# A change to a kernel

A Trainium2 kernel in raw Bass. Each change is traced through the code before it is run; then its result is given, and at the end why.

## The inputs

From the reference program:

~~~python
D_MODEL = 1024
BATCH = 1
SEQ = 512
DEPTH = 4
N_MIXERS = 3
N_FOX_LAYERS = (DEPTH + 2) // 3
N_GLA_LAYERS = (DEPTH + 1) // 3
N_GDN_LAYERS = DEPTH // 3
RMS_EPS = 1e-6
FOX_HEADS = 8
FOX_HEAD_DIM = D_MODEL // FOX_HEADS
FOX_WIDTH = FOX_HEADS * FOX_HEAD_DIM
FOX_BLOCK = 128
FOX_FGATE_BIAS = 3.0
FOX_IN_DIM = 4 * FOX_WIDTH + FOX_HEADS
GLA_HEADS = 4
GLA_KEY_DIM = D_MODEL // 2 // GLA_HEADS
GLA_VAL_DIM = D_MODEL // GLA_HEADS
GLA_WIDTH = GLA_HEADS * GLA_VAL_DIM
GLA_RANK = 16
GLA_TAU = 16.0
GLA_CHUNK = 64
GLA_IN_DIM = 2 * GLA_HEADS * GLA_KEY_DIM + 2 * GLA_WIDTH + GLA_RANK
GDN_QK_HEADS = 4
GDN_V_HEADS = 8
GDN_HEAD_DIM = D_MODEL // GDN_V_HEADS
GDN_WIDTH = GDN_V_HEADS * GDN_HEAD_DIM
GDN_CONV = 4
GDN_CHUNK = 64
GDN_CONV_DIM = 2 * GDN_QK_HEADS * GDN_HEAD_DIM + GDN_WIDTH
GDN_IN_DIM = GDN_CONV_DIM + GDN_WIDTH + 2 * GDN_V_HEADS
DEPTH_2 = 2
CHUNK = 64
Q_BLOCK = 128
N_MIXERS_2 = 2
ATTN_HEADS = 8
ATTN_HEAD_DIM = 64
ROPE_DIM = ATTN_HEAD_DIM // 4
def setup_inputs(seed=0):
    out = dict(first_inputs(seed))
    for name, value in second_inputs(seed + 1).items():
        if name != "x":
            out[name + "_2"] = value
    return out
def setup_inputs(seed=0):
    import zlib
    import numpy as np
    out = dict(_drawn_inputs(seed))
    spreads = {}
    factors = {'fox_q_gain': 8.0,
     'fox_k_gain': 8.0,
     'gla_o_gain': 3.705,
     'gdn_o_gain': 5.068,
     'attn_lambda_q1_2': 171.264,
     'attn_lambda_q2_2': 8.0,
     'attn_lambda_k2_2': 8.0,
     'attn_subln_g_2': 126.862,
     'attn_lambda_k1_2': 8.0}
    for name, (base, spread) in spreads.items():
        noise = np.random.default_rng([zlib.crc32(name.encode()), seed]).standard_normal(out[name].shape)
        drawn = base * np.exp(spread * noise) if base else spread * noise
        out[name] = jnp.asarray(drawn.astype(out[name].dtype))
    for name, factor in factors.items():
        out[name] = (out[name] * factor).astype(out[name].dtype)
    return out
~~~

## The kernel

This version passes the check below. Parts that the changes do not touch are left out, as marked.

~~~python
from contextlib import ExitStack
import concourse.bass as bass
import numpy as np
from concourse import mybir
F32 = mybir.dt.float32
F32R = mybir.dt.float32r
BF16 = mybir.dt.bfloat16
ALU = mybir.AluOpType
ACT = mybir.ActivationFunctionType
AX = mybir.AxisListType.X
P = 128
SEQ = 512
D = 1024
TT = SEQ // P
KT = D // P
COLS = 512
HALF = 4
D_FF = 2816
FT = D_FF // P
FOX_HEADS = 8
GLA_HEADS = 4
GLA_RANK = 16
GDN_QK = 4
GDN_V = 8
ATTN_HEADS = 8
CHUNK = 64
# ... lines 27 to 62 left out
def plan(layers):
# ... lines 64 to 66 left out
    def stage(kind, pairs=0, panels=0, full=0, filled=0, act=0, dve=0, gated=0,
              small=0, loads=0, rms=0, roots=0, squares=0, norms=0, **more):
        st = dict(kind=kind, panels=panels, n_full=full, n_act=act, n_dve=dve, **{k: at[k] for k in at if k != "mixer"})
# ... lines 70 to 72 left out
        before = stages[-1] if stages else None
# ... lines 74 to 82 left out
    def fill(norm, which=0):
        stage("fill", filled=8, dve=8, norm=norm, which=which, rms=int(norm == "rms"),
              roots=TT * (norm != "plain"))
    def loads(n):
        if n < len(layers) and layers[n] in PREP_LOADS:
            stage("loads", layer_kind=layers[n], layer=layers[:n].count(layers[n]), loads=PREP_LOADS[layers[n]])
    def project(weights, layer, col, panels, rows, by, to, gated=0, sides=()):
        stage("project", pairs=panels, panels=panels, full=3 * panels, weights=weights, layer=layer, col=col,
              rows=rows, by=by, to=to, sides=sides, nth_layer=n_fox if weights.startswith("fox") else 0, act=4 * panels * (by == "act"), dve=4 * panels * (by == "dve"), gated=gated,
              keep=ALPHA if weights in ("attn_w_o_2", "conv_w_out_2") else 1.0)
    n_fox = n_ffn = 0
    loads(0)
    for n, name in enumerate(layers):
        if name == "fox":
# ... lines 97 to 103 stand in the diff
            loads(n + 1)
            project("fox_w_out", n_fox, 0, 2, True, "dve", "residual")
            n_fox += 1
        if name == "gla":
            fill("rms", n)
            stage("prep", layer_kind="gla", layer=0, small=1)
            project("gla_w_in", 0, 2 * D, 2, False, "act", "silu D", sides=(None, "gla logits"))
            project("gla_w_in", 0, 0, 2, False, "dve", "A", sides=("gla gate 0", "gla gate 1"))
            project("gla_w_in", 0, D, 2, True, "dve", "C", sides=("gla gate 2", "gla gate 3"))
            stage("gla", gated=KT, squares=8, norms=1, roots=1)
            loads(n + 1)
            project("gla_w_out", 0, 0, 2, True, "dve", "residual")
# ... lines 116 to 122 stand in the diff
            project("gdn_w_out", 0, 0, 2, True, "dve", "residual")
        if name == "attn":
            fill("plain")
            stage("prep", layer_kind="attn", layer=0)
            project("attn_w_qkv_2", 0, 0, 2, False, "dve", "rotary A")
            project("attn_w_qkv_2", 0, D, 2, False, "dve", "rotary B")
            project("attn_w_qkv_2", 0, 2 * D, 2, True, "act", "copy C")
            stage("attn", gated=KT, squares=8, norms=1, roots=1)
            project("attn_w_o_2", 0, 0, 2, True, "dve", "residual")
            fill("ln1", n_ffn)
# ... lines 133 to 149 left out
def six_mixer_stack(nc, t, out):
# ... lines 151 to 153 left out
    with ctx:
        base = -(-nc.sbuf_base // 64) * 64
        KB = 1024
        def sb(name, offset_kb, shape, dt=F32):
            return nc.alloc_sbuf_tensor_at(name, shape, dt, offset=base + int(offset_kb * KB))
# ... lines 159 to 162 left out
        xt_hi = sb("xt_high", 64, [P, KT, SEQ], F32R)
        xt_lo = sb("xt_low", 80, [P, KT, SEQ], F32R)
        buf_a = sb("A", 96, [P, 8, SEQ])
        buf_b = sb("B", 112, [P, 8, SEQ])
        buf_c = sb("C", 128, [P, 8, SEQ])
        buf_d = sb("D", 144, [P, 8, SEQ])
# ... lines 169 to 177 left out
        norm_b = sb("norm_bias_rows", 196, [P, D])
        C0 = 200
        N_CONSTS = 8
        ident = sb("identity", C0, [P, P])
        ones = sb("ones", C0 + .5, [P, P])
        tri = sb("triangle", C0 + 1, [P, P])
        chunk_tri = sb("chunk_triangle", C0 + 1.5, [P, P])
        ident_b = sb("identity_bf16", C0 + 2, [P, P], BF16)
        mask_b = sb("causal_mask", C0 + 2.25, [P, P], BF16)
        mask2_b = sb("chunk_mask", C0 + 2.5, [P, P], BF16)
# ... lines 188 to 199 stand in the diff
        k_n = sb("k_normalised", 68, [P, 2, SEQ])
        squares = sb("squares", 72, [P, 2, SEQ])
        probs = sb("probs", 76, [P, 2, SEQ])
        probs_t = sb("probs_transposed", 80, [P, 2, TT, SEQ])
        pair_probs = sb("pair_probs", 64, [P, 2, 2, SEQ])
        rotary = sb("rotary_tables", 192, [P, 2, SEQ])
        rotary_in = sb("rotary_source", 196, [P, SEQ])
        rotary_sin = sb("rotary_shuffled", 198, [P, SEQ])
        lam_rows = sb("lambda_vectors", C0 + 5.375, [P, 4, 64])
        lam_work = sb("lambda_work", C0 + 6.375, [P, 64])
        low_rank = sb("gate_low_rank", 160, [P, SEQ])
# ... lines 211 to 233 left out
        small = sb("gate_columns", 197.5, [P, 8, 32])
# ... lines 235 to 242 left out
        bank = [ctx.enter_context(nc.psum_tensor(f"bank{n}", [P, SEQ], F32)) for n in range(8)]
# ... lines 244 to 252 left out
        dve_freed = sem("banks_freed_by_dve")
# ... lines 254 to 259 left out
        dve_step = sem("dve_own_step")
        act_step = sem("act_own_step")
        pool_step = sem("pool_own_step")
        consts = sem("constants_ready")
# ... lines 264 to 266 left out
        h_high = sem("hidden_high_done")
        h_low = sem("hidden_low_done")
        stored = sem("stored")
        mixer_loaded = sem("mixer_vectors_loaded")
        small_split = sem("small_weights_split")
        small_full = sem("small_logits_full")
        squares_done = sem("squares_done")
        squares_used = sem("squares_used")
        root_in = sem("root_wanted")
# ... lines 276 to 291 stand in the diff
            "state", "out_full", "out_free")}
        def solved(eng, g, tt, n, also=("act", "dve")):
            for name, steps in (("act", ACT_STEPS), ("dve", DVE_STEPS)):
                if n in steps and name in also:
                    eng.wait_ge(solve[name][g], len(steps) * tt + steps.index(n) + 1)
        def small_columns(name, layer, c0, n):
            return s_raw[:, :, 0:n], t[name][layer].rearrange("(kt p) n -> p kt n", p=P)[:, :, c0:c0 + n]
        def column(ap):
            return ap.rearrange("(p a) -> p a", a=1)
        def across(ap, times=1):
            return bass.AP(tensor=ap.tensor, offset=ap.offset, ap=[[0, P], [0, times]] + [list(d) for d in ap.ap])
        def prep_loads(st):
            kind, layer = st["layer_kind"], st["layer"]
            if kind == "fox":
# ... lines 306 to 312 stand in the diff
                        (cols[:, 4:6], t["gla_o_gain"][0].rearrange("(n p) -> p n", p=P))]
            if kind == "attn":
                return [(rotary[:, m], t["rotary"][m]) for m in range(2)] + [
                    (lam_rows[:, m:m + 1], across(t[f"attn_lambda_{n}_2"][0]))
                    for m, n in enumerate(("q1", "k1", "q2", "k2"))] + [(cols[:, 0:1], column(t["attn_subln_g_2"][0]))]
            if kind == "conv":
                return [(cols[:, 8 * k:8 * k + 8], t["conv_w_2"][0][k].rearrange("(n p) -> p n", p=P))
                        for k in range(3)]
            if kind == "gdn":
                return [small_columns("gdn_w_in", 0, 3 * D, 2 * GDN_V)] + [
# ... lines 323 to 332 left out
        def wait_all(eng, *needs):
# ... lines 334 to 336 left out
            eng.wait_ge(consts, N_CONSTS)
# ... lines 338 to 346 left out
        def _(sp):
            for tt in range(TT):
                sp.dma_start(x[:, tt], t["x"][0, tt * P:tt * P + P]).then_inc(x_loaded[tt], 16)
            def load_slot(pair, odd, parts):
                if not (isinstance(pair, int) and pair == 0):
                    sp.wait_ge(w_split, 2 * pair - 1 + odd)
                for dst, src in parts:
                    sp.dma_start(raw[:, odd][dst], src).then_inc(w_loaded[odd], 16)
# ... lines 355 to 396 left out
        def _(pool):
            pool.memset(ident[:], 0.0).then_inc(pool_step, 1)
            pool.memset(mask_b[:], 0.0).then_inc(pool_step, 1)
            pool.memset(mask2_b[:], 0.0).then_inc(pool_step, 1)
            pool.memset(tri[:], 1.0).then_inc(pool_step, 1)
            pool.memset(pick[:], 0.0).then_inc(pool_step, 1)
            pool.memset(ones[:], 1.0).then_inc(consts, 1)
            pool.wait_ge(pool_step, 5)
            pool.affine_select(out=ident[:], in_=ident[:], compare_op=ALU.not_equal, fill=1.0, base=0,
                               pattern=[[-1, P]], channel_multiplier=1).then_inc(consts, 1)
            pool.affine_select(out=mask_b[:], in_=mask_b[:], compare_op=ALU.is_ge, fill=NEG, base=0,
                               pattern=[[-1, P]], channel_multiplier=1).then_inc(consts, 1)
            pool.affine_select(out=mask2_b[0:CHUNK], in_=mask2_b[0:CHUNK], compare_op=ALU.is_ge, fill=NEG,
                               base=CHUNK - 1, pattern=[[-1, P]], channel_multiplier=0).then_inc(consts, 1)
            pool.affine_select(out=tri[:], in_=tri[:], compare_op=ALU.is_ge, fill=0.0, base=0,
                               pattern=[[1, P]], channel_multiplier=-1).then_inc(consts, 1)
            pool.wait_ge(consts, 5)
            pool.tensor_copy(ident_b[:], ident[:]).then_inc(consts, 1)
            pool.memset(pick[:, 15:16], 1.0).then_inc(consts, 1)
            pool.tensor_copy(chunk_tri[:], tri[:]).then_inc(pool_step, 1)
            pool.wait_ge(pool_step, 6)
            pool.memset(chunk_tri[0:CHUNK, CHUNK:], 0.0).then_inc(consts, 1)
            def split(pair, odd):
                pool.wait_ge(w_high, 2 * pair + odd + 1)
                pool.tensor_tensor(w_lo[:, odd], raw[:, odd], w_hi[:, odd].bitcast(F32), ALU.subtract)\
                    .then_inc(w_split, 1)
# ... lines 423 to 428 left out
        def _(pe):
            pe.wait_ge(consts, N_CONSTS)
            def all_free(st):
                for s, n in ((act_freed, st["act"]), (dve_freed, st["dve"])):
                    if n:
                        pe.wait_ge(s, n)
            def three(out_ap, left, right, first, last):
                lh, ll = left
                rh, rl = right
                pe.matmul(out_ap, lh, rh, start=first, stop=False)
                pe.matmul(out_ap, lh, rl, start=False, stop=False)
                return pe.matmul(out_ap, ll, rh, start=False, stop=last)
# ... lines 441 to 466 stand in the diff
                    pe.matmul(last[:], up_rows[0:GLA_RANK, h * P:h * P + P], low_rank[0:GLA_RANK],
                              start=True, stop=True).then_inc(gla["gates"], 1)
                    return {3: (gla["abs"], h + 1)}
                if name == "gdn sums":
                    columns = bank[4 * four + 2]
                    pe.wait_ge(gdn["g"], 1)
                    pe.matmul(columns[:, 0:32], chunk_tri[:], small[:, 0], start=True, stop=True)
                    pe.matmul(columns[:, 32:64], same_chunk, small[:, 0], start=True, stop=True)
                    for tt in range(TT):
                        ins = pe.matmul(last[0:GDN_V, tt * P:tt * P + P], small[:, 0, tt * GDN_V:(tt + 1) * GDN_V],
                                        chunk_tri[:], start=True, stop=True)
                    ins.then_inc(gdn["sums"], 1)
                    return {2: (gdn["columns"], 1)}
            def panel(pair, four, hi, lo, rows, wait_set, begin=dict, halves=1):
                n = SEQ // halves
                for half in range(halves):
                    tokens = slice(half * n, half * n + n)
                    for odd in range(2):
# ... lines 485 to 488 left out
                        for b in range(4):
                            if b in taken:
                                pe.wait_ge(*taken[b])
                            for k in range(HALF):
                                kt = HALF * odd + k
# ... lines 494 to 501 left out
            def panels(st, hi, lo, rows):
# ... lines 503 to 525 left out
                def one(j, four):
                    sides = st.get("sides", ())
# ... lines 528 to 530 left out
                    panel(st["pair"] + j, four, hi, lo, rows, lambda odd, half: set_is_free(j, odd, half), begin,
                          2 if filled and isinstance(j, int) and j == 0 else 1)
                one(0, 0)
                one(1, 1)
                if n == 4:
                    one(2, 0)
                    one(3, 1)
                elif n > 4:
                    with pe.Fori(1, n // 2) as i:
                        for j in range(2):
# ... lines 541 to 553 stand in the diff
                    pe.wait_ge(squares_done, st["squares"] + base + k + 1)
                    ins = pe.matmul(dst[0:n_rows], pick[:, 15 - row:15 - row + n_rows], squares[:, k % 2],
                                    start=k == 0, stop=k == len(rows) - 1)
                    ins.then_inc(squares_used, 1)
            def spread(st, n, counter, freed, n_rows, dst):
                if n >= 4:
                    pe.wait_ge(gated_raw, st["gated"] + freed(n))
                pe.matmul(dst[:], selector[0:n_rows, n], norm_r[0:n_rows], start=True, stop=True).then_inc(counter, 1)
            for st in stages:
                kind, nth = st["kind"], st["nth"]
                if kind == "fill":
                    all_free(st)
                    src = xn if st["norm"] == "rms" else x
                    for tt in range(TT):
                        pe.wait_ge(rows_ready, TT * nth + tt + 1)
                        for g in range(2):
                            for k in range(4):
                                kt = 4 * g + k
# ... lines 572 to 581 left out
                if kind == "ffn_down":
                    for chunk in range(2):
                        four = (1 + chunk) % 2
                        for slot in range(6):
# ... lines 586 to 595 left out
                            if chunk == 0:
                                pe.wait_ge(h_low, FT * nth + k0 + n)
# ... lines 598 to 606 left out
                if kind == "fox":
                    all_free(st)
                    pe.wait_ge(fox["consts"], nth + 1)
                    def spread_norms(h):
                        if h:
                            pe.wait_ge(fox["qk_ready"], 16 * nth + 2 * h)
                        for m in range(2):
                            pe.matmul(bank[m][:], selector[0:16, 8 * m + h], norm_r[0:16], start=True, stop=True)\
                                .then_inc(fox["norm_full"], 1)
                    def scores(n):
                        h, i = divmod(n, TT)
                        pe.wait_ge(fox["qk_ready"], 16 * nth + 2 * h + 2)
                        if n >= 3:
                            pe.wait_ge(fox["exps"], 32 * nth + n - 2)
                        dst, keys = bank[2 + n % 3], (i + 1) * P
# ... lines 622 to 624 left out
                        pe.matmul(dst[:, i * P:keys], ident_b[:], mask_b[:], start=False, stop=True)\
                            .then_inc(fox["scores"], 1)
                    def turn(n):
                        h, i = divmod(n, TT)
                        pe.wait_ge(fox["normed"], 32 * nth + n + 1)
                        if n >= 2:
                            pe.wait_ge(fox["turned_used"], 32 * nth + n - 1)
# ... lines 632 to 634 left out
                        ins.then_inc(fox["turned"], 1)
                    def weigh(h):
                        pe.wait_ge(fox["turned_used"], 32 * nth + TT * (h + 1))
# ... lines 638 to 643 left out
                    pe.wait_ge(fox["cum_rows"], nth + 1)
# ... lines 645 to 659 left out
                if kind == "attn":
                    all_free(st)
                    def pair_scores(n):
                        h, i = divmod(n, TT)
                        if n >= 3:
                            pe.wait_ge(diff["exps"], 2 * n - 4)
                        keys = (i + 1) * P
                        for c in range(2):
                            dst, rows = bank[2 * (n % 3) + c], slice(CHUNK * c, CHUNK * c + CHUNK)
                            pe.matmul(dst[:, 0:keys], buf_a[rows, h, i * P:i * P + P], buf_b[rows, h, 0:keys],
                                      start=True, stop=False)
                            pe.matmul(dst[:, i * P:keys], ident_b[:], mask2_b[:], start=False, stop=True)\
                                .then_inc(diff["scores"], 1)
                    def turn_pair(n):
# ... lines 674 to 680 left out
                        ins.then_inc(diff["turned"], 1)
# ... lines 682 to 704 left out
                if kind == "gla":
                    all_free(st)
                    pe.wait_ge(gla["keys"], GLA_HEADS)
                    for tt in range(TT):
                        if tt >= 2:
                            pe.wait_ge(gla["keys_rows"], tt - 1)
# ... lines 711 to 713 left out
                        ins.then_inc(gla["keys_turned"], 1)
# ... lines 715 to 722 left out
                    pe.wait_ge(gla["keys_rows"], TT)
                    for tt in range(TT):
# ... lines 725 to 735 left out
                        for half in range(2):
                            c = 2 * tt + half
                            rows = slice(CHUNK * half, CHUNK * half + CHUNK)
# ... lines 739 to 762 left out
                if kind == "gdn":
                    all_free(st)
                    pe.wait_ge(gdn["silu"], 16)
                    norm_sums(st, list(range(8)), 8, bank[1])
                    pe.wait_ge(rows_r, st["norms"] + 1)
                    for n in range(8):
                        if n >= 2:
                            pe.wait_ge(gdn["qk_ready"], n - 1)
                        pe.matmul(bank[4 + n % 2][:], selector[0:8, n], norm_r[0:8], start=True, stop=True)\
                            .then_inc(gdn["spread"], 1)
                    pe.wait_ge(gdn["qk_ready"], 8)
                    for tt in range(TT):
                        if tt >= 2:
                            pe.wait_ge(gdn["keys_rows"], tt - 1)
# ... lines 777 to 779 left out
                        ins.then_inc(gdn["keys_full"], 1)
# ... lines 781 to 788 left out
                    pe.wait_ge(gdn["factors"], 1)
# ... lines 790 to 862 left out
                    def read_state(c, g):
                        tt, rows = c // 2, slice(CHUNK * (c % 2), CHUNK * (c % 2) + CHUNK)
# ... lines 865 to 880 left out
                    def write_state(c, g):
                        tt, rows = c // 2, slice(CHUNK * (c % 2), CHUNK * (c % 2) + CHUNK)
# ... lines 883 to 907 left out
        def _(act):
            steps = [0]
            def link(ins):
                steps[0] += 1
                ins.then_inc(act_step, 1)
                act.wait_ge(act_step, steps[0])
            def load_norm(norm, which):
                vectors = [(norm_w, "norm_w")] if norm == "rms" else [(norm_w, norm + "_g_2"), (norm_b, norm + "_b_2")]
                for dst, name in vectors:
                    act.dma_start(dst[:], across(t[name][which])).then_inc(rows_loaded, 16)
            def load_vectors(st):
                if st["gated"]:
                    act.wait_ge(gated_low, st["gated"])
                for dst, src in prep_loads(st):
                    with nc.allow_non_contiguous_dma(reason="a few kilobytes of small vectors"):
                        act.dma_start(dst, src).then_inc(mixer_loaded, 16)
# ... lines 924 to 945 left out
                    act.activation(o, src, ACT.Square).then_inc(squares_done, 1)
            def behind(st, n):
                if st["to"] == "gate G":
                    high(st, n)
                else:
                    act.wait_ge(dve_freed, st["dve"] + n + 1)
                    dst = buf_a[:, n] if n < 8 else buf_b[:, n - 8]
                    act.activation(dst, dst, ACT.Silu).then_inc(gdn["silu"], 1)
            def side(st, name):
# ... lines 955 to 962 stand in the diff
                    link(act.activation(gate_abs[:, h % 2], gate_abs[:, h % 2], ACT.Exp, scale=-1.0))
                    act.activation(gate_abs[:, h % 2], gate_abs[:, h % 2], ACT.Ln, bias=1.0).then_inc(gla["log"], 1)
                    act.wait_ge(gla["sums"], h + 1)
                    act.activation(decayed[:, h], gate_log[:, h % 2], ACT.Exp, scale=1 / 16.0)\
# ... lines 967 to 973 stand in the diff
                    act.activation(vec[:, 0:32], vec[:, 0:32], ACT.Exp).then_inc(gdn["logs"], 1)
                    act.activation(small[:, 5], small[:, 5], ACT.Sigmoid).then_inc(gdn["logs"], 1)
                if name == "gdn sums":
                    act.wait_ge(gdn["columns"], 1)
                    act.activation(small[:, 4], small[:, 2], ACT.Exp).then_inc(gdn["exps"], 1)
                    act.activation(small[:, 3], small[:, 3], ACT.Exp).then_inc(gdn["exps"], 1)
            for odd in range(2):
                weights_high(0, odd)
            for st in stages:
                kind, nth = st["kind"], st["nth"]
# ... lines 984 to 987 left out
                if kind == "fill":
                    if nth:
                        act.wait_ge(rows_ready, TT * nth)
# ... lines 991 to 1002 left out
                    def transposed_high(tt):
                        for g in range(2):
                            act.wait_ge(fill_full, 8 * nth + 2 * tt + g + 1)
# ... lines 1006 to 1023 left out
                if kind == "project":
                    func, name = (ACT.Silu if "silu" in st["to"] else ACT.Copy), st["to"].split()[-1]
                    dst = {"A": buf_a, "B": buf_b, "C": buf_c, "D": buf_d}.get(name)
# ... lines 1027 to 1059 left out
                if kind == "fox":
# ... lines 1061 to 1064 left out
                    def exponentials(n):
                        i = n % TT
                        act.wait_ge(fox["max"], 32 * nth + n + 1)
                        if n >= 2:
                            act.wait_ge(fox["turned"], 32 * nth + n - 1)
                        keys = (i + 1) * P
                        act.activation(probs[:, n % 2, 0:keys], bank[2 + n % 3][:, 0:keys], ACT.Exp,
                                       bias=soft[:, n % 4:n % 4 + 1], accum_out=soft[:, 4 + n % 4:5 + n % 4])\
                            .then_inc(fox["exps"], 1)
                    def take_turned(n):
                        h, i = divmod(n, TT)
                        act.wait_ge(fox["turned"], 32 * nth + n + 1)
                        if h >= 2 and i == 0:
                            act.wait_ge(fox["out_full"], 8 * nth + h - 1)
# ... lines 1079 to 1090 left out
                if kind == "attn":
                    act.wait_ge(diff["lam_in"], 1)
                    act.activation(lam_work[:, 0:2], lam_work[:, 0:2], ACT.Exp).then_inc(diff["lam_out"], 1)
                    def pair_exponentials(n):
                        i = n % TT
                        keys = (i + 1) * P
                        for c in range(2):
                            act.wait_ge(diff["max"], 2 * n + c + 1)
                            if n >= 2:
                                act.wait_ge(diff["turned"], n - 1)
                            k = 2 * (n % 2) + c
                            act.activation(pair_probs[:, n % 2, c, 0:keys], bank[2 * (n % 3) + c][:, 0:keys], ACT.Exp,
                                           bias=soft[:, k:k + 1], accum_out=soft[:, 4 + k:5 + k])\
                                .then_inc(diff["exps"], 1)
                    def take_pair(n):
                        h, i = divmod(n, TT)
                        act.wait_ge(diff["turned"], n + 1)
# ... lines 1108 to 1129 left out
                if kind == "gla":
                    for tt in range(TT):
                        act.wait_ge(gla["keys_turned"], tt + 1)
                        if tt == 0:
                            act.wait_ge(gla["keys"], GLA_HEADS)
                        act.activation(k_rows[:, tt], bank[tt % 2][:], ACT.Copy).then_inc(gla["keys_rows"], 1)
# ... lines 1136 to 1146 left out
                if kind == "gdn":
# ... lines 1148 to 1150 left out
                    for tt in range(TT):
                        act.wait_ge(gdn["keys_full"], tt + 1)
                        act.activation(key_rows[:, tt], bank[6 + tt % 2][:], ACT.Copy).then_inc(gdn["keys_rows"], 1)
                    def decays(tt, g):
                        s, four = solve["decays"][g], slice(4 * g, 4 * g + 4)
                        act.wait_ge(solve["differences"][g], 2 * tt + 1)
                        act.activation(x2[:, four], x2[:, four], ACT.Exp, scale=-1.0).then_inc(s, 1)
                        act.wait_ge(solve["differences"][g], 2 * tt + 2)
                        o = qk_dec[tt % 2][:, four]
                        act.activation(o, o, ACT.Exp).then_inc(s, 1)
                        act.activation(x3[:, four], bank[2 * g][:].rearrange("p (a n) -> p a n", n=P), ACT.Exp)\
                            .then_inc(s, 1)
                    def take_step(tt, g, n):
# ... lines 1164 to 1167 left out
                        dst = {1: x2, 2: x3, 3: x4, 5: x1, 6: x2, 8: x3, 10: x4, 11: x1, 12: x3, 13: x4, 15: x1,
# ... lines 1169 to 1188 left out
        def _(dve):
            steps = [0]
            def link(ins):
                steps[0] += 1
                ins.then_inc(dve_step, 1)
                dve.wait_ge(dve_step, steps[0])
            def low(st, h):
                dve.wait_ge(gated_high, st["gated"] + h + 1)
                dve.tensor_tensor(g_lo[:, h], gated_tile(st, h)[:], g_hi[:, h].bitcast(F32), ALU.subtract).then_inc(gated_low, 1)
# ... lines 1198 to 1211 left out
            def make_selector(counter, n=16):
                dve.tensor_copy(selector[:, 0:n], ident[:, 0:n].unsqueeze(2).to_broadcast([P, n, P]))\
                    .then_inc(counter, 1)
            def taps(y, u, weights):
                last = len(weights) - 1
                link(dve.tensor_scalar(y, u, weights[last], None, ALU.mult))
                for k in range(last):
                    s = last - k
                    link(dve.scalar_tensor_tensor(y[:, s:], u[:, :SEQ - s], weights[k], y[:, s:], ALU.mult, ALU.add))
            def prep(st):
# ... lines 1222 to 1230 stand in the diff
                        ins = dve.reduce_sum(lam_work[:, m:m + 1], lam_rows[:, 2 * m], AX)
                        if m == 0:
                            link(ins)
                    ins.then_inc(diff["lam_in"], 1)
                    link(dve.tensor_scalar(cols[:, 1:2], cols[:, 0:1], 1.0 - LAM_INIT, None, ALU.mult))
                if st["layer_kind"] == "fox":
                    link(dve.scalar_tensor_tensor(cols[:, 2:3], cols[:, 0:1], float(P) ** -.5, cols[:, 1:2],
                                                  ALU.mult, ALU.mult))
                    make_selector(fox["consts"])
            def by_tile(ap):
# ... lines 1241 to 1264 stand in the diff
                    dve.wait_ge(gla["gates"], h + 1)
                    if h >= 2:
                        dve.wait_ge(gla["decays"], 2 * h - 2)
                    link(dve.tensor_scalar(x_, last[:], cols[:, h:h + 1], None, ALU.add))
                    dve.scalar_tensor_tensor(a_, x_, -1.0, x_, ALU.mult, ALU.max).then_inc(gla["abs"], 1)
                    dve.wait_ge(gla["abs"], h + 1)
                    link(dve.tensor_scalar(x_, x_, 0.0, None, ALU.min))
# ... lines 1272 to 1280 stand in the diff
                        .then_inc(gdn["logits"], 1)
                    dve.wait_ge(gdn["logs"], 3)
                    link(dve.scalar_tensor_tensor(small[:, 0], small[:, 0], 0.0, small[:, 1], ALU.max, ALU.add))
                    dve.scalar_tensor_tensor(small[:, 0], small[:, 0], -1.0, vec[:, 0:32], ALU.mult, ALU.mult)\
                        .then_inc(gdn["g"], 1)
                    link(dve.tensor_scalar(small[:, 6], small[:, 5], -1.0, None, ALU.mult))
                if name == "gdn sums":
                    columns = bank[4 * four + 2]
                    dve.wait_ge(gdn["sums"], 1)
                    link(dve.tensor_copy(small[:, 2], columns[:, 0:32]))
                    link(dve.tensor_copy(cum_rows[0:GDN_V], last[0:GDN_V]))
                    dve.tensor_tensor(small[:, 3], columns[:, 32:64], small[:, 2], ALU.subtract)\
                        .then_inc(gdn["columns"], 1)
                    dve.wait_ge(gdn["exps"], 2)
                    link(dve.tensor_tensor(small[:, 4], small[:, 4], small[:, 5], ALU.mult))
            norm_loads = 0
            dve.wait_ge(consts, N_CONSTS)
            for st in stages:
                kind, nth = st["kind"], st["nth"]
                if kind in ("fill", "last_norm"):
# ... lines 1301 to 1305 left out
                    def statistics(tt):
# ... lines 1307 to 1311 left out
                        if norm in ("ln1", "ln2"):
                            dve.wait_ge(dve_freed, st["dve"] - TT + tt + 1)
                            sums, mv = stat[:, 16:28], soft[:, 2 * tt:2 * tt + 2]
# ... lines 1315 to 1339 left out
                    def transposed_low(tt):
                        for n in (2 * tt, 2 * tt + 1):
                            g = n % 2
                            dve.wait_ge(xt_high, 8 * nth + n + 1)
                            at = (slice(None), slice(4 * g, 4 * g + 4), slice(tt * P, tt * P + P))
                            dve.tensor_tensor(xt_lo[at], bank[n][:].rearrange("p (k n) -> p k n", k=4),
                                              xt_hi[at].bitcast(F32), ALU.subtract).then_inc(dve_freed, 1)
# ... lines 1347 to 1357 left out
                if kind in ("project", "ffn_down"):
                    to = st.get("to", "residual")
                    keep = st.get("keep", ALPHA)
                    for j in range(st["panels"]):
                        if j < len(st.get("sides", ())) and st["sides"][j]:
                            side(st, st["sides"][j], j % 2)
                        for b in range(4 if st.get("by", "dve") == "dve" else 0):
# ... lines 1365 to 1368 left out
                            if to in ("A", "B", "C"):
                                dst = {"A": buf_a, "B": buf_b, "C": buf_c}[to]
                                o = c_rows[:, b, COLS * j:COLS * j + COLS] if st["rows"] else dst[:, n]
                                dve.tensor_copy(o, src[:]).then_inc(dve_freed, 1)
                            if to == "residual":
                                o = x[:, b, COLS * j:COLS * j + COLS]
                                dve.scalar_tensor_tensor(o, o, keep, src[:], ALU.mult, ALU.add).then_inc(dve_freed, 1)
                            if to.startswith("rotary"):
                                scale = 64 ** -.5 if to[-1] == "A" else 1.0
                                dst = (buf_a if to[-1] == "A" else buf_b)[:, n]
# ... lines 1379 to 1410 left out
                if kind == "ffn_up":
                    def up(j, four, first=False):
                        for m in range(2):
# ... lines 1414 to 1418 left out
                            if not first:
                                dve.wait_ge(h_low, FT * nth + 2 * j + m - 1)
                            dve.tensor_tensor(hidden[:, m], gate_act[:, m], bank[4 * four + 2 + m][:], ALU.mult)\
                                .then_inc(dve_freed, 1)
                        for m in range(2):
                            dve.wait_ge(h_high, FT * nth + 2 * j + m + 1)
# ... lines 1425 to 1427 left out
                            dve.tensor_tensor(o, hidden[:, m], hi.bitcast(F32), ALU.subtract).then_inc(h_low, 1)
# ... lines 1429 to 1432 left out
                if kind == "fox":
                    norm_rows(st, bank[2], 16, P, RMS_EPS)
                    def normalise(h):
                        dve.wait_ge(fox["norm_full"], 16 * nth + 2 * h + 2)
                        dve.scalar_tensor_tensor(q_n[:, h % 2], buf_a[:, h], cols[:, 2:3], bank[0][:],
                                                 ALU.mult, ALU.mult).then_inc(fox["qk_ready"], 1)
                        dve.tensor_tensor(k_n[:, h % 2], buf_b[:, h], bank[1][:], ALU.mult)\
                            .then_inc(fox["qk_ready"], 1)
                    def row_max(n):
                        dve.wait_ge(fox["scores"], 32 * nth + n + 1)
                        dve.tensor_reduce(soft[:, n % 4:n % 4 + 1], bank[2 + n % 3][:, 0:(n % TT + 1) * P], AX,
                                          ALU.max, negate=True).then_inc(fox["max"], 1)
                    def divide(n):
                        dve.wait_ge(fox["exps"], 32 * nth + n + 1)
# ... lines 1447 to 1450 left out
                    def gate(h):
                        dve.wait_ge(fox["out_full"], 8 * nth + h + 1)
# ... lines 1453 to 1472 left out
                if kind == "attn":
# ... lines 1474 to 1479 left out
                    def pair_max(n):
                        for c in range(2):
                            k = 2 * (n % 2) + c
                            dve.wait_ge(diff["scores"], 2 * n + c + 1)
                            if n >= 2:
                                dve.wait_ge(diff["exps"], 2 * (n - 2) + c + 1)
                            dve.tensor_reduce(soft[:, k:k + 1], bank[2 * (n % 3) + c][:, 0:(n % TT + 1) * P], AX,
                                              ALU.max, negate=True).then_inc(diff["max"], 1)
                    def mix(n):
                        dve.wait_ge(diff["exps"], 2 * n + 2)
# ... lines 1490 to 1503 left out
                    for h in range(ATTN_HEADS):
                        dve.wait_ge(diff["spread"], h + 1)
# ... lines 1506 to 1512 left out
                if kind == "gla":
                    dve.wait_ge(w_used[1], st["pair"])
                    for h in range(GLA_HEADS):
                        dve.wait_ge(gla["decays"], 2 * h + 2)
# ... lines 1517 to 1521 left out
                        dve.tensor_tensor(o, k, d_[:, :, CHUNK - 1:CHUNK].to_broadcast([P, 8, CHUNK]), ALU.mult)\
                            .then_inc(gla["keys"], 1)
# ... lines 1524 to 1552 left out
                    for n in range(8):
                        h = n // 2
                        dve.wait_ge(gla["spread"], h + 1)
# ... lines 1556 to 1564 left out
                if kind == "gdn":
# ... lines 1566 to 1584 left out
                    dve.tensor_copy(small[:, 7], small[:, 4]).then_inc(gdn["factors"], 1)
# ... lines 1586 to 1592 left out
                    def build(tt, g, turn):
# ... lines 1594 to 1616 left out
                        if turn == 3:
                            keys = key_rows[:, tt, 2 * g * P:(2 * g + 2) * P].rearrange("p (a n) -> p a n", n=P)
# ... lines 1619 to 1627 left out
                    def take_step(tt, g, n):
# ... lines 1629 to 1644 left out
                        if n == 14:
                            at = slice(tt * GDN_V + 4 * g, tt * GDN_V + 4 * g + 4)
                            keys = key_rows[:, tt, 2 * g * P:(2 * g + 2) * P].rearrange("p (a n) -> p a n", n=P)
                            dve.tensor_tensor(by_pair(x3[:, four]), paired(keys), by_pair(wide(small[:, 4, at])), ALU.mult)\
                                .then_inc(solve["kbg"][g], 1)
                    def new_values(c, g):
                        tt, rows = c // 2, slice(CHUNK * (c % 2), CHUNK * (c % 2) + CHUNK)
# ... lines 1652 to 1710 left out
~~~

## The check

Each version is built for the chip and then run in the instruction-level simulator with its race detector on. The run must end, and the outputs must be finite and agree with the reference within bounds. A version can fail by a data race, a semaphore race, a deadlock, NaN or inf, wrong values, a read of memory that it has not written, or a refusal by the build. The simulator fills memory that was never written with NaN and refuses most reads of bytes that still belong to an earlier tile.

## Change 1, to the kernel above

~~~diff
--- before.py
+++ after.py
@@ -97,7 +97,7 @@
             fill("rms", n)
             stage("prep", layer_kind="fox", layer=n_fox, small=1)
             project("fox_w_in", n_fox, 0, 2, False, "dve", "A", sides=(None, "fox logits"))
-            project("fox_w_in", n_fox, D, 2, False, "dve", "B", sides=("fox sums",))
+            project("fox_w_in", n_fox, D, 2, False, "dve", "B")
             project("fox_w_in", n_fox, 3 * D, 2, False, "act", "silu D")
             project("fox_w_in", n_fox, 2 * D, 2, True, "dve", "C")
             stage("fox", layer=n_fox, gated=KT, squares=16, norms=1, roots=1)
@@ -116,7 +116,7 @@
         if name == "gdn":
             fill("rms", n)
             stage("prep", layer_kind="gdn", layer=0, small=1)
-            project("gdn_w_in", 0, 0, 4, False, "dve", "conv", sides=(None, "gdn logits", "gdn sums"))
+            project("gdn_w_in", 0, 0, 4, False, "dve", "conv", sides=(None, "gdn logits", "gdn turned", "gdn sums"))
             project("gdn_w_in", 0, 2 * D, 2, False, "act", "silu D")
             stage("gdn", gated=KT, squares=16, norms=2, roots=2)
             loads(n + 1)
@@ -188,12 +188,14 @@
         stat = sb("row_statistics", C0 + 2.75, [P, 32])
         soft = sb("softmax_statistics", C0 + 2.875, [P, 32])
         s_raw = sb("small_raw", C0 + 3, [P, KT, 16])
-        s_hi = sb("small_high", C0 + 3.5, [P, KT, 16], F32R)
-        s_lo = sb("small_low", C0 + 4, [P, KT, 16], F32R)
+        s_pair = sb("small_high_and_low", 112, [P, KT, P], F32R)
+        small_sum = sb("small_low_rows", 116, [P, SEQ])
+        small_rows = sb("small_rows", 118, [P, SEQ])
         cols = sb("columns", C0 + 4.5, [P, 96])
         vec = sb("vectors", C0 + 4.875, [P, 64])
-        logf = sb("log_forget", C0 + 5.125, [P, 32])
-        logf_e = sb("log_forget_part", C0 + 5.25, [P, 32])
+        logf = sb("log_forget", 118, [P, SEQ])
+        logf_e = sb("log_forget_part", 120, [P, SEQ])
+        every_one = sb("scan_ones", 122, [P, SEQ])
         cum_rows = sb("cumulated_rows", C0 + 5.375, [P, SEQ])
         pick = sb("column_pick", C0 + 7.375, [P, 31])
         q_n = sb("q_normalised", 64, [P, 2, SEQ])
@@ -276,16 +278,16 @@
         root_out = sem("root_done")
         rows_r = sem("norm_rows_done")
         fox = {n: sem("fox_" + n) for n in (
-            "consts", "logits", "log", "cum_in", "cum_full", "cum_rows", "norm_full", "qk_ready", "scores",
+            "consts", "logits", "log", "cum_rows", "norm_full", "qk_ready", "scores",
             "exps", "normed", "max", "turned", "turned_used", "out_full")}
         diff = {n: sem("attn_" + n) for n in (
             "selector", "lam_in", "lam_out", "scores", "max", "exps", "mixed", "turned", "turned_used", "out_full",
             "out_taken", "spread")}
         gla = {n: sem("gla_" + n) for n in (
-            "low", "low_turned", "low_rows", "gates", "abs", "log", "sums", "decays", "keys", "keys_turned", "keys_rows",
+            "low_rows", "gates", "abs", "log", "sums", "decays", "keys", "keys_turned", "keys_rows",
             "inner_full", "inner", "out_full", "out_taken", "update", "state", "spread")}
         gdn = {n: sem("gdn_" + n) for n in (
-            "silu", "logits", "logs", "g", "sums", "columns", "exps", "factors", "spread", "qk_ready", "keys_full",
+            "silu", "rows", "turned", "logits", "logs", "g", "sums", "columns", "exps", "factors", "spread", "qk_ready", "keys_full",
             "keys_rows", "values_full", "values_rows", "selector", "norm_spread")}
         solve = {n: [sem(f"gdn_{n}_{g}") for g in range(2)] for n in (
             "build_full", "differences", "decays", "lower", "late", "full", "act", "dve", "kbg", "ws", "v_new", "update",
@@ -306,7 +308,7 @@
                 return [small_columns("fox_w_in", layer, 4 * D, FOX_HEADS),
                         (cols[:, 0:1], column(t["fox_q_gain"][layer])),
                         (cols[:, 1:2], column(t["fox_k_gain"][layer])),
-                        (vec[:, 0:32].rearrange("p (t n) -> p t n", n=8), across(t["fox_b_f"][layer], TT))]
+                        (cols[0:FOX_HEADS, 3:4], column(t["fox_b_f"][layer]))]
             if kind == "gla":
                 return [small_columns("gla_w_in", 0, 3 * D, GLA_RANK), (up_rows[0:GLA_RANK], t["gla_w_gate_up"][0]),
                         (cols[:, 0:4], t["gla_b_gate"][0].rearrange("(n p) -> p n", p=P)),
@@ -441,26 +443,16 @@
             def side(st, name, four):
                 last, nth = bank[4 * four + 3], st["nth_layer"]
                 if name.endswith("logits"):
-                    kind = name.split()[0]
-                    n, (s, v) = {"fox": (FOX_HEADS, (fox["logits"], nth + 1)), "gla": (GLA_RANK, (gla["low"], 1)),
-                                 "gdn": (2 * GDN_V, (gdn["logits"], 1))}[kind]
-                    small_logits(st, n, last)
-                    if kind == "gla":
-                        pe.wait_ge(gla["low"], 1)
-                        for tt in range(TT):
-                            ins = pe.transpose(bank[4 * four + 2][0:GLA_RANK, tt * P:tt * P + P],
-                                               vec[:, tt * GLA_RANK:(tt + 1) * GLA_RANK], ident[:])
-                        ins.then_inc(gla["low_turned"], 1)
-                        return {2: (gla["low_rows"], 1)}
-                    return {3: (s, v)}
-                if name == "fox sums":
-                    pe.wait_ge(fox["cum_in"], nth + 1)
-                    for jt in range(TT):
-                        for tt in range(jt + 1):
-                            ins = pe.matmul(last[0:8, jt * P:jt * P + P], logf[:, 8 * tt:8 * tt + 8],
-                                            (tri if tt == jt else ones)[:], start=tt == 0, stop=tt == jt)
-                    ins.then_inc(fox["cum_full"], 1)
-                    return {3: (fox["cum_rows"], nth + 1)}
+                    small_logits(st, last)
+                    return {3: {"fox": (fox["logits"], nth + 1), "gla": (gla["low_rows"], 1),
+                                "gdn": (gdn["rows"], 1)}[name.split()[0]]}
+                if name == "gdn turned":
+                    pe.wait_ge(gdn["rows"], 1)
+                    for tt in range(TT):
+                        ins = pe.transpose(last[:, 2 * GDN_V * tt:2 * GDN_V * (tt + 1)],
+                                           small_rows[0:2 * GDN_V, tt * P:tt * P + P], ident[0:2 * GDN_V, 0:2 * GDN_V])
+                    ins.then_inc(gdn["turned"], 1)
+                    return {3: (gdn["logits"], 1)}
                 if name.startswith("gla gate"):
                     h = int(name[-1])
                     pe.wait_ge(gla["low_rows"], 1)
@@ -541,13 +533,12 @@
                             one(2 * i + j, j)
                     if n % 2:
                         one(n - 1, 0)
-            def small_logits(st, n, dst):
+            def small_logits(st, dst):
                 pe.wait_ge(small_split, st["small"])
-                for tt in range(TT):
-                    for kt in range(KT):
-                        ins = three(dst[:, tt * n:tt * n + n],
-                                    [v[:, kt, tt * P:tt * P + P] for v in (xt_hi, xt_lo)],
-                                    [v[:, kt, 0:n] for v in (s_hi, s_lo)], kt == 0, kt == KT - 1)
+                for kt in range(KT):
+                    for v in (xt_hi, xt_lo):
+                        ins = pe.matmul(dst[:], s_pair[:, kt], v[:, kt], start=kt == 0 and v is xt_hi,
+                                        stop=kt == KT - 1 and v is xt_lo)
                 ins.then_inc(small_full, 1)
             def norm_sums(st, rows, n_rows, dst, base=0, norm=0):
                 for k, row in enumerate(rows):
@@ -955,8 +946,9 @@
                 nth = st["nth_layer"]
                 if name == "fox logits":
                     act.wait_ge(fox["logits"], nth + 1)
-                    link(act.activation(logf_e[:], logf_e[:], ACT.Exp, scale=-1.0))
-                    act.activation(logf_e[:], logf_e[:], ACT.Ln, bias=1.0).then_inc(fox["log"], 1)
+                    e = logf_e[0:FOX_HEADS]
+                    link(act.activation(e, e, ACT.Exp, scale=-1.0))
+                    act.activation(e, e, ACT.Ln, bias=1.0).then_inc(fox["log"], 1)
                 if name.startswith("gla gate"):
                     h = int(name[-1])
                     act.wait_ge(gla["abs"], h + 1)
@@ -967,7 +959,7 @@
                         .then_inc(gla["decays"], 1)
                     act.activation(grown[:, h], gate_log[:, h % 2], ACT.Exp, scale=-1 / 16.0)\
                         .then_inc(gla["decays"], 1)
-                if name == "gdn logits":
+                if name == "gdn turned":
                     act.wait_ge(gdn["logits"], 1)
                     link(act.activation(small[:, 1], small[:, 1], ACT.Exp, scale=-1.0))
                     act.activation(small[:, 1], small[:, 1], ACT.Ln, bias=1.0).then_inc(gdn["logs"], 1)
@@ -1222,9 +1214,10 @@
                 dve.wait_ge(mixer_loaded, 16 * st["loads"])
                 n = {"fox": FOX_HEADS, "gla": GLA_RANK, "gdn": 2 * GDN_V}.get(st["layer_kind"])
                 if n:
-                    link(dve.tensor_copy(s_hi[:, :, 0:n], s_raw[:, :, 0:n]))
-                    dve.tensor_tensor(s_lo[:, :, 0:n], s_raw[:, :, 0:n], s_hi[:, :, 0:n].bitcast(F32), ALU.subtract)\
-                        .then_inc(small_split, 1)
+                    link(dve.memset(s_pair[:].bitcast(F32), 0.0))
+                    link(dve.tensor_copy(s_pair[:, :, 0:n], s_raw[:, :, 0:n]))
+                    dve.tensor_tensor(s_pair[:, :, 32:32 + n], s_raw[:, :, 0:n], s_pair[:, :, 0:n].bitcast(F32),
+                                      ALU.subtract).then_inc(small_split, 1)
                 if st["layer_kind"] == "attn":
                     for m in range(2):
                         link(dve.tensor_tensor(lam_rows[:, 2 * m], lam_rows[:, 2 * m], lam_rows[:, 2 * m + 1], ALU.mult))
@@ -1241,24 +1234,30 @@
                 return ap.rearrange("p (t n) -> p t n", t=TT)
             def side(st, name, four):
                 last, nth = bank[4 * four + 3], st["nth_layer"]
+                if name.endswith("logits"):
+                    n = {"fox": FOX_HEADS, "gla": GLA_RANK, "gdn": 2 * GDN_V}[name.split()[0]]
+                    dve.wait_ge(small_full, st["small"])
+                    link(dve.tensor_copy(small_sum[0:n], last[32:32 + n]))
                 if name == "fox logits":
-                    dve.wait_ge(small_full, st["small"])
-                    link(dve.tensor_tensor(logf[:], last[:, 0:32], vec[:, 0:32], ALU.add))
-                    dve.scalar_tensor_tensor(logf_e[:], logf[:], -1.0, logf[:], ALU.mult, ALU.max)\
-                        .then_inc(fox["logits"], 1)
-                    link(dve.tensor_scalar(logf[:], logf[:], 0.0, None, ALU.min))
+                    x_, e = logf[0:FOX_HEADS], logf_e[0:FOX_HEADS]
+                    link(dve.scalar_tensor_tensor(x_, last[0:FOX_HEADS], cols[0:FOX_HEADS, 3:4], small_sum[0:FOX_HEADS],
+                                                  ALU.add, ALU.add))
+                    dve.scalar_tensor_tensor(e, x_, -1.0, x_, ALU.mult, ALU.max).then_inc(fox["logits"], 1)
+                    dve.memset(every_one[0:FOX_HEADS], 1.0)
+                    dve.wait_ge(fox["logits"], nth + 1)
+                    link(dve.tensor_scalar(x_, x_, 0.0, None, ALU.min))
                     dve.wait_ge(fox["log"], nth + 1)
-                    dve.tensor_tensor(logf[:], logf_e[:], logf[:], ALU.subtract).then_inc(fox["cum_in"], 1)
-                if name == "fox sums":
-                    dve.wait_ge(fox["cum_full"], nth + 1)
-                    dve.tensor_copy(cum_rows[0:8], last[0:8]).then_inc(fox["cum_rows"], 1)
+                    link(dve.tensor_tensor(x_, x_, e, ALU.subtract))
+                    dve.tensor_tensor_scan(cum_rows[0:FOX_HEADS], every_one[0:FOX_HEADS], x_, 0.0, ALU.mult, ALU.add)\
+                        .then_inc(fox["cum_rows"], 1)
                 if name == "gla logits":
-                    dve.wait_ge(small_full, st["small"])
-                    dve.tensor_copy(vec[:, 0:64], last[:, 0:64]).then_inc(gla["low"], 1)
+                    dve.tensor_tensor(low_rank[0:GLA_RANK], last[0:GLA_RANK], small_sum[0:GLA_RANK], ALU.add)\
+                        .then_inc(gla["low_rows"], 1)
                     link(dve.memset(resets[:], 1.0))
                     link(dve.memset(resets[:].rearrange("p (c l) -> p c l", l=CHUNK)[:, :, 0:1], 0.0))
-                    dve.wait_ge(gla["low_turned"], 1)
-                    dve.tensor_copy(low_rank[0:GLA_RANK], bank[4 * four + 2][0:GLA_RANK]).then_inc(gla["low_rows"], 1)
+                if name == "gdn logits":
+                    dve.tensor_tensor(small_rows[0:2 * GDN_V], last[0:2 * GDN_V], small_sum[0:2 * GDN_V], ALU.add)\
+                        .then_inc(gdn["rows"], 1)
                 if name.startswith("gla gate"):
                     h = int(name[-1])
                     x_, a_ = gate_log[:, h % 2], gate_abs[:, h % 2]
@@ -1272,9 +1271,9 @@
                     dve.wait_ge(gla["log"], h + 1)
                     link(dve.tensor_tensor(a_, x_, a_, ALU.subtract))
                     dve.tensor_tensor_scan(x_, resets[:], a_, 0.0, ALU.mult, ALU.add).then_inc(gla["sums"], 1)
-                if name == "gdn logits":
+                if name == "gdn turned":
                     a, b = [last[:, 0:64].rearrange("p (t m n) -> p m t n", t=TT, m=2)[:, m] for m in range(2)]
-                    dve.wait_ge(small_full, st["small"])
+                    dve.wait_ge(gdn["turned"], 1)
                     link(dve.tensor_tensor(by_tile(small[:, 0]), a, by_tile(vec[:, 32:64]), ALU.add))
                     link(dve.tensor_copy(by_tile(small[:, 5]), b))
                     dve.scalar_tensor_tensor(small[:, 1], small[:, 0], -1.0, small[:, 0], ALU.mult, ALU.max)\
~~~

### Trace

1. Hunks in order.
- Plan: fox project B loses `sides=("fox sums",)`. The gdn conv project gets `"gdn turned"` at j=2 and moves `"gdn sums"` to j=3.
- Buffers: `s_hi`/`s_lo` are replaced by `s_pair` at 112 KB. New or moved are `small_sum` (116), `small_rows` and `logf` (118), `logf_e` (120) and `every_one` (122).
- Semaphores: fox loses cum_in and cum_full, gla loses low and low_turned, gdn gains rows and turned.
- Loads: the fox bias now goes to `cols[0:8, 3:4]`.
- PE side: the logits side is shared, there is a "gdn turned" transpose, and "fox sums" is gone. `small_logits` becomes 16 matmuls over `dst[:]`.
- ACT side: fox acts on 8 rows, and the gdn logits work moves to "gdn turned".
- DVE prep: memset of `s_pair`, high part in columns 0:n, low part in 32:32+n.
- DVE side: `small_sum` copy, the fox scan, the gla add, the gdn rows and gdn turned.

2. Space. `s_pair` is 8*128*4 = 4096 bytes, 112 to 116 KB. Each of the others is 512*4 = 2 KB, so the last ends at 124 KB. All lie inside `buf_b` (112 to 128), and no total grows. The names `small_rows` and `logf` share 118 to 120. One is used in gdn and the other in fox, so they are not live together.

3. Is `small_logits` right? `pe.matmul(dst[:], s_pair[:, kt], v[:, kt], ...)` has K=128, M=128, N=512, which fills one 2 KiB bank. Start is at kt=0 with `xt_hi`, stop at kt=7 with `xt_lo`. Rows 0:n hold high weights times (high+low) tokens, and rows 32:32+n hold low weights times the same. Columns of `s_pair` outside these come from the memset, so every byte read is written. The full 16 products form one group, and their sum is `last[0:n] + last[32:32+n]`. The low*low product is extra, and harmless.

4. Operand rules. `s_pair[:].bitcast(F32)` is memset on DVE and the tile is later read as F32R. Zero has the same bits in both. The Trainium skill does not say that an F32R operand needs a producer of that dtype, so a small doubt remains. The copy `small_sum[0:n]` from `last[32:32+n]` starts in quadrant 1 of PSUM and has one input. Each two-input instruction here reads at most one tensor from PSUM. `small_sum` is written under `link` before its read.

5. Does `buf_b` get overwritten too early in fox? DVE waits `small_full`, so PE has finished with `s_pair`. It then waits `fox["log"]`, so ACT has finished with `logf_e`. Project B writes `buf_b` on DVE only afterwards, behind the scan in the FIFO. That closes it. `every_one` is set before a `link` on a later DVE instruction, whose completion follows the memset; the scan comes after that wait.

6. Gdn: panel 2 writes `buf_b[:, 0..3]`, which covers 118 to 120 KB. Could this hit `small_rows` while PE transposes it? DVE runs `side` for j=2 first, and that side has `dve.wait_ge(gdn["turned"], 1)` before the panel copies. The increment is on the last of four transposes. The copies therefore follow the reads.

7. Gdn layout. Transpose tt writes `last[:, 16*tt:16*tt+16]`, so columns are (t m n) with m=2, n=8. The DVE view `"p (t m n) -> p m t n"` matches. `gdn["logits"]` reaches 1 after both `a` and `b` were read under `link`, and PE waits `{3: (gdn["logits"], 1)}` before reusing bank 3. "gdn sums" at j=3 has four=1 and uses banks 6 and 7; both sides compute the same index. It waits `gdn["g"]`, which comes from the j=2 side. The ACT calls that walk the sides are left out; at j=2 the dependence has the form the sums side had before.

8. Gla. `low_rank[0:16]` gets `last[0:16] + small_sum[0:16]` and increments `low_rows` once. Both the returned wait and the gate matmul want 1. `decayed` and `grown` have unprinted addresses, but they are written after `gla["sums"]`, later than the PE read of `s_pair`.

9. Fox loads: the list still has four entries, so the count is unchanged. `cols[0:8, 3:4]` is one bias per head row, disjoint from columns 0 to 2. `vec` is not needed by the new fox side.

10. Fox values. With x the logit, the old sequence was:
- `logf_e = |x|`, then ACT gives ln(1+exp(-|x|)).
- `logf = min(x, 0)`.
- `dve.tensor_tensor(logf[:], logf_e[:], logf[:], ALU.subtract)`, that is ln(1+exp(-|x|)) - min(x,0).

For x=3 this is 0.0486 - 0 = +0.0486, the negative of log sigmoid. The matmuls with `tri` and `ones` (positive entries) summed it over tokens, so `cum_rows` rose from 0.05 to about 25 at token 511.

11. The new sequence ends `link(dve.tensor_tensor(x_, x_, e, ALU.subtract))`, that is min(x,0) - ln(1+exp(-|x|)). For x=3 this is -0.0486. Is the sign restored later? The scan is `tensor_tensor_scan(cum_rows[0:FOX_HEADS], every_one..., x_, 0.0, ALU.mult, ALU.add)`: state = 1*state + x_. After token 0 it is -0.0486, after token 1 -0.097, and at token 511 about -25. `cum_rows` now holds the negative of what it held.

12. Does a reader change with it? The fox stage waits `pe.wait_ge(fox["cum_rows"], nth + 1)`, and neither it nor `scores` is in any hunk. Their lines using the rows are partly left out, but they are the same in both versions and were right for a positive sum. In a row-wise softmax only the key's term matters, and it must be minus the cumulated log gate, as the old rows gave. With the sign turned, distant keys gain up to about 25 in the exponent instead of losing it. The gla gate uses the order `x_, a_` correctly because `decayed` uses `scale=1 / 16.0` and `grown` uses `scale=-1 / 16.0` on a negative sum; fox used the opposite convention.

13. Is the result finite? `row_max` is subtracted before `ACT.Exp`, so exponents stay at or below 0 and the division has a sum of at least about 1. No NaN follows.

14. Weighing. Waits and overlaps that are printed close. The F32 memset of an F32R tile is a minor build risk. The reversed sign in the fox cumulated gate is certain on every schedule and alters attention in both fox layers strongly. The forecast is finite but wrong output.

Verdict before the run: it gives wrong values (chance of passing: 5 in 100).

### Result

The version failed with a data race.

~~~text
RaceCondition: Single-core race (core 0)
WRITE(B_56) without proper synchronization with prior op READ(log_forget_83) which is DVE instruction #52, but this WRITE is only synchronized with DVE instructions through #51.
Prior Instruction I-14316 : DVE TensorScalarPtr wait:S[dve_own_step]>=27 out=[dt.float32@cumulated_rows_86_set:[[512, 8], [1, 512]]] in=[dt.float32@scan_ones_85_set:[[512, 8], [1, 512]], 0, dt.float32@log_forget_83_set:[[512, 8], [1, 512]]] op0=AluOpType.mult reverse0=False op1=AluOpType.add reverse1=False apply_transpose=False is_tensor_scalar_addr=False is_scalar_tensor_tensor=True is_tensor_tensor_scan=True negate_second_output=False  update:S[fox_cum_rows]++1
Current Instruction I-14332 : DVE TensorCopy wait:S[odd_slot_used]>=3 out=[dt.float32@B_56_set+1536:[[4096, 128], [1, 512]]] in=[dt.float32@bank3_set:[[512, 128], [1, 512]]]  update:S[banks_freed_by_dve]++1
~~~

## Trying a fix

Instruction #52, the `tensor_tensor_scan`, reads `log_forget`; `link` on the `tensor_tensor` before it covers only #51. The race is a project B copy writing `B` from element 1536, byte 6144, hence at 118 KB, exactly where `logf` now lies. The scan increments `fox["cum_rows"]`, but only PE waits on it, and DVE queue order, on which step 5 relies, is no completion. Moving `logf` into `buf_b` set this off. DVE must wait for the scan before side returns; one wait also covers `every_one`. The gla links and the gdn `turned` wait already cover their reads. A second fault is that of steps 10 to 12: the swapped subtraction negates `cum_rows` for unchanged readers. Restoring `e` minus `x_` mends it at its source.

~~~diff
--- before.py
+++ after.py
@@ -1248,7 +1248,8 @@
                     link(dve.tensor_scalar(x_, x_, 0.0, None, ALU.min))
                     dve.wait_ge(fox["log"], nth + 1)
-                    link(dve.tensor_tensor(x_, x_, e, ALU.subtract))
+                    link(dve.tensor_tensor(x_, e, x_, ALU.subtract))
                     dve.tensor_tensor_scan(cum_rows[0:FOX_HEADS], every_one[0:FOX_HEADS], x_, 0.0, ALU.mult, ALU.add)\
                         .then_inc(fox["cum_rows"], 1)
+                    dve.wait_ge(fox["cum_rows"], nth + 1)
                 if name == "gla logits":
                     dve.tensor_tensor(low_rank[0:GLA_RANK], last[0:GLA_RANK], small_sum[0:GLA_RANK], ALU.add)\
~~~

The wait follows the scan's own increment, so it cannot deadlock, and its count `nth + 1` matches one scan per fox layer. Every later write of `buf_b` by DVE is then ordered after both scan inputs are read. The swap restores the positive sum that the unchanged readers took before. No space or count changes. The remaining risk is a second race or a wrong value in gla or gdn that the early stop hid; most of it looks closed. Chance of passing: 77 in 100.

The patched version passed the check.

The run confirms that the wait and the swap together pass the check, though not on a chip; the swap was not tested alone. The patch cures the race. "DVE must wait for the scan before side returns" is too strict: the first write of B that touches a scan input is `buf_b[:, 3]`, so a wait before that copy would do. That only PE waits on `fox["cum_rows"]`, and how the readers use the sign of the rows, rest partly on lines that are left out.

## Why change 1 failed

The race detector's message shows the rule: a compute write over bytes that an earlier compute instruction reads needs a wait, direct or through other waits, or an explicit drain, that orders it after that reader's completion, even on one engine. Before the change `logf` lay outside B, at `C0 + 5.125`. Whether a chip would show this write-after-read race was not run and is unclear, with other copies between. For the sign, the unchanged readers take the rising sum of `logf_e` minus `logf`; the reversed difference would give wrong values on a chip as well (not run).

The trace in hindsight. Step 5 went wrong. It asked the right question, then closed it with "Project B writes `buf_b` on DVE only afterwards, behind the scan in the FIFO." Queue order was taken for completion order. The removed "fox sums" side had also made PE wait on `fox["cum_rows"]` before it filled the bank of the first copy that overlaps `logf`; with that side kept, this wait would have ordered the copy. The addresses, the missing wait and the kernel's habit of linking dependent DVE steps were all printed. Step 14 repeated the error with "Waits and overlaps that are printed close."

Steps 10 to 12 argue a second fault: the printed code shows the sign reversed and no hunk changes a reader, though the lines that use the rows are partly left out. The race stopped the first run with no report on values, and the patched version, which passes, contains the swap; no run tested the reversed sign with the race cured. The forecast of a finite but wrong output missed the failure that came first.

To carry over. When scratch is moved into a buffer that a later stage overwrites, check for each last reader, same engine included, that some wait, direct or through another engine, or an explicit drain orders the overwrite after its completion. List the waits that went away with a removed block.
